# S5 state-space, attention and gated feed-forward blocks over 512 tokens

A Trainium2 kernel in Tile, and a series of changes to it. Each change is traced through the code, then its result is given.

The residual stream lives feature-major in `e.h`, whose eight [128, 512] float32 slices are `e.hT`. Weights stream from HBM through `WStream`, which splits them into high and low parts, and TensorE forms each product with them from three matmuls (as in `mm3`). All PSUM work uses eight bank tags `b0` to `b7` with one slot each, so a tile of a bank is first written only after the earlier tile of that bank is released. In the S5 block, `START` and `ORDER` list the steps by hand, and the integers in `ORDER` advance the generator `filler`, which runs the projections of the next groups. The down projection of the last `ffn` puts tokens on the output partitions, adds the residual and stores the result by DMA.

## The inputs

The reference program's inputs, by name, type and shape:

~~~text
x: float32 [1, 512, 1024]
a_norm: float32 [1, 1024]
a_w_in: float32 [1, 1024, 1024]
a_lam_re: float32 [1, 64, 64]
a_lam_im: float32 [1, 64, 64]
a_b_re: float32 [1, 64, 64, 16]
a_b_im: float32 [1, 64, 64, 16]
a_c_re: float32 [1, 64, 16, 64]
a_c_im: float32 [1, 64, 16, 64]
a_d: float32 [1, 1024]
a_log_dt: float32 [1, 64]
a_w_glu: float32 [1, 1024, 2048]
kv_norm: float32 [1024]
w_kv: float32 [1024, 2048]
k_norm: float32 [64]
b_norm: float32 [1, 1024]
b_w_q: float32 [1, 1024, 1024]
b_q_norm: float32 [1, 64]
b_w_o: float32 [1, 1024, 1024]
ffn_norm: float32 [2, 1024]
ffn_w_up: float32 [2, 1024, 5632]
ffn_conv_w: float32 [2, 3, 2816]
ffn_conv_b: float32 [2, 2816]
ffn_w_down: float32 [2, 2816, 1024]
~~~

## The kernel

This version passes the check below. Parts that the changes do not touch are left out, as marked.

~~~python
import math
from contextlib import ExitStack
import concourse.bass as bass
import concourse.tile as tile
from concourse import mybir
from concourse.masks import make_identity
F32 = mybir.dt.float32
F32R = mybir.dt.float32r
BF16 = mybir.dt.bfloat16
AF = mybir.ActivationFunctionType
ALU = mybir.AluOpType
PSUM = bass.MemoryType.PSUM
P = 128
T = 512
D = 1024
DC = D // P
FF = 2816
FC = FF // P
NH = 16
HD = 64
EPS = 1e-6
LINE = 16
def lined(make, shape, dt, **kw):
    n = math.prod(shape[1:])
    if n % LINE == 0:
        return make(shape, dt, **kw)
    t = make([shape[0], -(-n // LINE) * LINE], dt, **kw)[:, :n]
    return t if len(shape) == 2 else t.rearrange("p (a b) -> p a b", b=shape[2])
SQ_DVE = (True, False, True)
class Env:
    def __init__(self, ctx, tc):
        self.tc = tc
        self.nc = tc.nc
        self.sb = ctx.enter_context(tc.tile_pool(name="sb", bufs=1))
        self.pp = ctx.enter_context(tc.tile_pool(name="pp", bufs=1, space=PSUM))
# ... lines 36 to 38 left out
        self.ident = self.tile([P, P], F32, "ident")
        make_identity(nc, self.ident)
        self.ones = self.tile([P, P], F32, "ones")
        nc.vector.memset(self.ones, 1.0)
        self.epst = self.tile([P, 1], F32, "epst")
        nc.vector.memset(self.epst, EPS)
        self.h = self.tile([P, DC, T], F32, "hT")
        self.hT = [self.h[:, i] for i in range(DC)]
    def tile(self, shape, dt, tag, bufs=1):
        self.n += 1
        return lined(self.sb.tile, shape, dt, name=f"t{self.n}_{tag}", tag=tag, bufs=bufs)
    def scope(self, name):
        return self.tc.tile_pool(name=name, bufs=1, reuse_waits="tile")
    def pt(self, pool, shape, dt, tag, bufs=1):
        self.n += 1
        return lined(pool.tile, shape, dt, name=f"p{self.n}_{tag}", tag=tag, bufs=bufs)
    def bank(self, i=None):
        if i is None:
            i = self.bi
            self.bi = (self.bi + 1) % 8
        self.n += 1
        return self.pp.tile([P, T], F32, name=f"b{self.n}_{i}", tag=f"b{i}", bufs=1)
class WStream:
    RAW, OUT = 3, 3
# ... lines 63 to 72 left out
    def _load(self, i):
        ap, nk, nc_, gain = self.plan[i][:4]
        t = self.e.tile([P, nk, nc_], F32, "wraw", self.RAW)
        self.e.nc.sync.dma_start(t, ap.rearrange("(k p) c -> p k c", p=P))
        self.raw[i] = t
    def ahead(self, n):
        while self.ld < n:
            self._load(self.ld)
            self.ld += 1
    def split(self, n):
        while self.sp < n:
            self.high(self.sp)
            self.low(self.sp)
    def high(self, i):
# ... lines 87 to 89 left out
        hi = e.tile([P, nk, nc_], F32R, "whi", self.OUT)
# ... lines 91 to 96 left out
    def low(self, i):
# ... lines 98 to 101 left out
        lo = e.tile([P, nk, nc_], F32R, "wlo", self.OUT)
# ... lines 103 to 111 left out
    def take(self):
        i = self.i
        self.i += 1
        n = len(self.plan)
        while self.ld < min(n, i + self.look + self.RAW - 1):
            if self.ld - self.sp >= self.RAW:
                self.split(self.sp + 1)
            self.ahead(self.ld + 1)
        self.split(min(n, i + self.look))
        return self.done.pop(i)
def split_x(e, srcs, gain, tag="x"):
    nc = e.nc
    hi = [e.tile([P, T], F32R, f"{tag}hi{i}") for i in range(len(srcs))]
    lo = [e.tile([P, T], F32R, f"{tag}lo{i}") for i in range(len(srcs))]
    for i, s in enumerate(srcs):
        split_one(e, s, hi[i], lo[i], None if gain is None else gain[:, i : i + 1])
    return hi, lo
# ... lines 129 to 136 left out
def exp_ln_tables(e):
    nc = e.nc
    e.tc.keep_in_program_order(nc.scalar.add_instruction(
        mybir.InstLoadActFuncSet(name=nc.get_next_instruction_name(), act_func_set_id=6, ins=[], outs=[])))
def rsqrt_act(e, out, ms, shape, tag):
    nc = e.nc
    y = e.tile(shape, F32, f"{tag}y")
    t = e.tile(shape, F32, f"{tag}t")
# ... lines 145 to 149 left out
def rsqrt(*args):
    for _ in rsqrt_steps(*args):
        pass
def rsqrt_steps(e, out, ms, shape, tag):
    v = e.nc.vector
    i = e.tile(shape, mybir.dt.int32, f"{tag}i")
    t = e.tile(shape, F32, f"{tag}t")
# ... lines 157 to 164 left out
def sum_sq(e, pool, srcs, v=True):
    nc = e.nc
    acc = e.pt(pool, [P, T], F32, "ssacc")
    for i, s in enumerate(srcs):
        t = e.pt(pool, [P, T], F32, "sstmp", 2) if i else acc
        nc.scalar.activation(t, s, AF.Square)
# ... lines 171 to 173 left out
def rstd_cols(e, acc, bank=None):
# ... lines 175 to 178 left out
    ms = e.tile([P, 4], F32, "rsms")
    nc.vector.tensor_scalar(out=ms, in0=ps[:, 0:4], scalar1=1.0 / D, scalar2=EPS, op0=ALU.mult, op1=ALU.add)
    r = e.tile([P, 4], F32, "rstd4", 2)
# ... lines 182 to 193 left out
def mm3(nc, ps, whi, wlo, xhi, xlo, start, stop):
    nc.tensor.matmul(ps, whi, xhi, start=start, stop=False)
    nc.tensor.matmul(ps, whi, xlo, start=False, stop=False)
    nc.tensor.matmul(ps, wlo, xhi, start=False, stop=stop)
def fm_chunk(e, ws, ps, pieces, xhi, xlo):
    k = 0
    tot = sum(pieces)
    for nk in pieces:
        whi, wlo = ws.take()
        for j in range(nk):
            mm3(e.nc, ps, whi[:, j], wlo[:, j], xhi[k], xlo[k], k == 0, k == tot - 1)
            k += 1
def ffn_plan(w_up, w_down, last):
    plan = []
    for f in range(FC):
        for c0 in (FF + f * P, f * P):
            plan.append((w_up[:, c0 : c0 + P], DC, P, None))
    if not last:
        for d in range(DC):
            k = 0
# ... lines 214 to 221 left out
LAST_DOWN = ((2, 3, 6, 7), (4, 5, 0, 1))
TURN_H = (3, 6, 9, 12)
def turn_h(e, i):
    pss = [e.bank(6 + j) for j in range(2)]
    for j, ps in enumerate(pss):
        for tb in range(4):
            c = slice(tb * P, (tb + 1) * P)
            e.nc.tensor.transpose(ps[:, c], e.hT[2 * i + j][:, c], e.ident)
    for j, ps in enumerate(pss):
        e.nc.scalar.copy(e.hT[2 * i + j], ps)
def ffn(e, ws, gain, cw, cb, out=None):
    nc = e.nc
    with e.scope("ffn") as pool:
        xhi, xlo = split_x(e, e.hT, gain)
        acc = sum_sq(e, pool, e.hT, SQ_DVE[out is not None])
        rr = rstd_rows(e, pool, rstd_cols(e, acc, 7), 7)
        ahi = [e.pt(pool, [P, T], F32R, f"ahi{f}") for f in range(FC)]
        alo = [e.pt(pool, [P, T], F32R, f"alo{f}") for f in range(FC)]
        for f in range(FC):
            if out is not None and f in TURN_H:
                turn_h(e, TURN_H.index(f))
            pg = e.bank((2 * f) % 6)
            fm_chunk(e, ws, pg, (8,), xhi, xlo)
            g = e.pt(pool, [P, T], F32, "fg", 2)
            nc.vector.tensor_tensor(out=g, in0=pg, in1=rr, op=ALU.mult)
            c = e.pt(pool, [P, T], F32, "fc", 2)
            nc.scalar.activation(c, g, AF.Identity, scale=cw[:, 2, f : f + 1], bias=cb[:, f : f + 1])
            for s, tap in ((1, 1), (2, 0)):
                nc.vector.scalar_tensor_tensor(
                    out=c[:, s:], in0=g[:, : T - s], scalar=cw[:, tap, f : f + 1], in1=c[:, s:],
                    op0=ALU.mult, op1=ALU.add)
            nc.scalar.activation(c, c, AF.Silu)
            pv = e.bank((2 * f + 1) % 6)
            fm_chunk(e, ws, pv, (8,), xhi, xlo)
            v = e.pt(pool, [P, T], F32, "fv", 2)
            nc.vector.tensor_tensor(out=v, in0=pv, in1=rr, op=ALU.mult)
            nc.vector.tensor_tensor(out=v, in0=v, in1=c, op=ALU.mult)
            split_one(e, v, ahi[f], alo[f])
        if out is None:
            for d in range(DC):
                ps = e.bank(6 + d % 2)
# ... lines 263 to 265 left out
        else:
            for cg in range(2):
                pss = [e.bank(b) for b in LAST_DOWN[cg]]
                o = e.pt(pool, [P, 4, T], F32, "fo")
                for k in range(0, FC, 2):
# ... lines 271 to 273 left out
                    for j, tb in order:
                        xh = ahi[k + j][:, tb * P : (tb + 1) * P]
                        xl = alo[k + j][:, tb * P : (tb + 1) * P]
                        st = k + j == FC - 1
                        nc.tensor.matmul(pss[tb], xh, whi[:, j], start=k + j == 0, stop=False)
                        nc.tensor.matmul(pss[tb], xh, wlo[:, j], start=False, stop=False)
                        nc.tensor.matmul(pss[tb], xl, whi[:, j], start=False, stop=st)
                for tb in range(4):
                    res = e.h[:, 4 * cg : 4 * cg + 4, tb * P : (tb + 1) * P]
                    col = slice(cg * T, (cg + 1) * T)
                    n = 2 if cg == 1 and tb == 3 else 1
                    for i in range(n):
                        w, dd = T // n, 4 // n
                        c = slice(i * w, (i + 1) * w)
                        nc.vector.tensor_tensor(
                            out=o[:, tb, c].rearrange("p (d c) -> p d c", c=P), in0=pss[tb][:, c].rearrange("p (d c) -> p d c", c=P),
                            in1=res[:, i * dd : (i + 1) * dd], op=ALU.add)
                        (nc.scalar if tb < 2 else nc.sync).dma_start(
                            out[tb * P : (tb + 1) * P, col][:, c], o[:, tb, c])
def attn_plan(w_kv, w_q, gkv, gb):
    plan = []
    for g in range(4):
        for w, c0, gain in ((w_kv, 0, gkv), (w_q, 0, gb), (w_kv, D, gkv)):
            for k in (0, 4):
                plan.append((w[k * P : (k + 4) * P, c0 + g * 256 : c0 + (g + 1) * 256], 4, 256, gain[:, k : k + 4]))
    return plan
def wo_plan(w_o):
    plan = []
    for a, b in WO_PARTS[:-1]:
        n = D // (b - a)
        plan += [(w_o[a * P : b * P, c : c + n], b - a, n, None) for c in range(0, D, n)]
    return plan + [(w_o[i * P : (i + 1) * P], 1, D, None) for i in range(*WO_PARTS[-1])]
# ... lines 306 to 316 left out
MAIN_RATIO = 0.792
WO_RATIO = 0.743
TURNS = tuple((head, kind) for head in range(2) for kind in ("k", "q"))
PAIR = (
# ... lines 321 to 323 left out
LAST_BANKS = 6
DIRECT = 4
WO_PARTS = ((0, 4), (4, 6), (6, 8))
ZB = 3
WB = 7
SB = 1
RB = 2
KB = 1
class Attention:
    def __init__(self, e, pool, ws, c, grow, xhi, xlo, r4):
# ... lines 334 to 337 left out
        self.v = {}
        self.st = {}
        self.r4sq = self.t([P, 4], F32, "r4sq")
        e.nc.vector.tensor_tensor(out=self.r4sq, in0=r4, in1=r4, op=ALU.mult)
# ... lines 342 to 351 left out
    def t(self, shape, dt, tag, bufs=1):
        self.e.n += 1
        return lined(self.pool.tile, shape, dt, name=f"a{self.e.n}_{tag}", tag=tag, bufs=bufs)
    def project(self, g):
        e, nc, ws = self.e, self.nc, self.ws
        for i, kind in enumerate(("k", "q", "v")):
            b0 = 2 * i if g == 0 else 0
            pss = [e.bank(b0), e.bank(b0 + 1)]
            reg = [pss[tb // 2][:, (tb % 2) * 256 : (tb % 2) * 256 + 256] for tb in range(4)]
            for piece in range(2):
                whi, wlo = ws.take()
                for j in range(4):
                    k = 4 * piece + j
                    for tb in range(4):
                        xh = self.xhi[k][:, tb * P : (tb + 1) * P]
                        xl = self.xlo[k][:, tb * P : (tb + 1) * P]
                        st = k == 0 and tb % 2 == 0
                        nc.tensor.matmul(reg[tb], xh, whi[:, j], start=st, stop=False, skip_group_check=True)
                        nc.tensor.matmul(reg[tb], xh, wlo[:, j], start=False, stop=False, skip_group_check=True)
                        nc.tensor.matmul(reg[tb], xl, whi[:, j], start=False, stop=k == 7, skip_group_check=True)
                    yield
            if kind == "v":
                v = self.t([P, 4, 256], F32, "v", 2)
                for tb in range(4):
                    nc.scalar.activation(v[:, tb], reg[tb], AF.Copy, scale=self.r4[:, tb : tb + 1])
                self.v[g] = v
            else:
                raw = self.t([P, 16, HD], F32, "raw", RB)
                for b in range(2):
                    nc.scalar.copy(raw[:, 8 * b : 8 * b + 8].rearrange("p a b -> p (a b)"), pss[b])
                kh = self.t([P, 16, HD], F32, "kh", KB)
                nc.scalar.activation(kh, raw, AF.Square)
                ms = self.t([P, 4, 4], F32, "hms")
                flat = lambda t: t.rearrange("p a b -> p (a b)")
                nc.vector.tensor_reduce(out=flat(ms), in_=kh, axis=mybir.AxisListType.X, op=ALU.add)
                nc.vector.tensor_tensor(
                    out=ms, in0=ms, in1=self.r4sq.unsqueeze(2).broadcast_to([P, 4, 4]), op=ALU.mult)
                nc.vector.tensor_scalar(out=ms, in0=ms, scalar1=EPS, scalar2=None, op0=ALU.add)
                f = self.t([P, 4, 4], F32, "hf")
                rsqrt(e, flat(f), flat(ms), [P, 16], "hr")
                nc.vector.tensor_tensor(
                    out=f, in0=f, in1=self.r4.unsqueeze(2).broadcast_to([P, 4, 4]), op=ALU.mult)
                kh = self.t([P, 16, HD], F32, "kh", KB)
                nc.vector.tensor_tensor(
                    out=kh, in0=raw, in1=flat(f).unsqueeze(2).broadcast_to([P, 16, HD]), op=ALU.mult)
                if kind == "q":
                    nc.gpsimd.tensor_tensor(
                        out=kh, in0=kh, in1=self.grow.unsqueeze(1).broadcast_to([P, 16, HD]), op=ALU.mult)
                ks = self.t([P, 16, 2, HD], F32R, f"{kind}s", SB)
                nc.scalar.copy(ks[:, :, 0], kh)
                nc.vector.tensor_tensor(out=ks[:, :, 1], in0=kh, in1=ks[:, :, 0], op=ALU.subtract)
                self.st[g, kind] = ks
            yield
    def zbank(self):
        b = self.e.bank(2 + self.zb % ZB)
        self.zb += 1
        return b
    def tbank(self):
        b = self.e.bank((5, 7)[self.tb % 2])
        self.tb += 1
        return b
    def steps(self, pair):
# ... lines 414 to 488 left out
        def pstep(u):
# ... lines 490 to 497 left out
            else:
# ... lines 499 to 504 left out
                else:
                    hi, lo = (e.tile([P, T], F32R, f"x{n}{pair}") for n in ("hi", "lo"))
# ... lines 507 to 509 left out
    def schedule(self):
        S = {0: self.steps(0)}
# ... lines 512 to 514 left out
        for p in range(9):
            for step in PAIR:
# ... lines 517 to 521 left out
                if 0 <= at < 8:
                    if at not in S:
                        S[at] = self.steps(at)
                    name = name.rstrip("+-")
                    S[at][name](*(TURNS[int(what)] if name == "tr" else (what,)))
            yield
def wo_part(e, ws, o, pairs, last):
# ... lines 529 to 531 left out
    def add(d, ps):
        nc.vector.tensor_tensor(out=e.hT[d], in0=ps, in1=e.hT[d], op=ALU.add)
    if not last:
        for i in pairs:
# ... lines 536 to 538 left out
            hi[i] = e.tile([P, T], F32R, f"xhi{i}")
            lo[i] = e.tile([P, T], F32R, f"xlo{i}")
            split_one(e, o[i], hi[i], lo[i])
        n = DC // len(pairs)
        for c in range(0, DC, n):
            whi, wlo = ws.take()
            for d in range(c, c + n):
                ps = e.bank(d % 2)
                col = slice((d - c) * P, (d - c + 1) * P)
                for j, i in enumerate(pairs):
                    mm3(nc, ps, whi[:, j, col], wlo[:, j, col], hi[i], lo[i], j == 0, j == len(pairs) - 1)
                    yield
                add(d, ps)
    else:
        w = {}
        for d0, d1 in ((0, LAST_BANKS), (LAST_BANKS, DC)):
            pss = [e.bank(d) for d in range(d0, d1)]
            for j, i in enumerate(pairs):
                if i not in w:
                    while i >= len(o):
                        yield
                    hi[i], lo[i] = o[i]
                    w[i] = ws.take()
                whi, wlo = w[i]
                for d, ps in zip(range(d0, d1), pss):
                    col = slice(d * P, (d + 1) * P)
                    mm3(nc, ps, whi[:, 0, col], wlo[:, 0, col], hi[i], lo[i], j == 0, j == len(pairs) - 1)
# ... lines 566 to 568 left out
def attention(e, ws, grow, r4=None):
    nc = e.nc
    with e.tc.tile_pool(name="attn", bufs=1, reuse_waits="tile") as pool:
        xhi, xlo = split_x(e, e.hT, None)
        if r4 is None:
            r4 = rstd_cols(e, sum_sq(e, pool, e.hT, False), 7)
        c = attn_consts(e, pool)
# ... lines 576 to 596 left out
G = 64
NP = 32
L = 8
C = T // L
TWO_PI = 2.0 * math.pi
INV_2PI = 1.0 / TWO_PI
MAGIC = 12582912.0
PI_A = 6.28125
PI_B = 0.0019350051879882812
PI_C = TWO_PI - PI_A - PI_B
PI_LIM = 3.1415925
GLU_PASSES = ((0, 4, 256), (4, 4, 256))
WIN_POOL = (0, 4)
ROT_POOL = 2
TAB_BUFS = 1
START_MANUAL = {mybir.EngineType.PE, mybir.EngineType.Activation, mybir.EngineType.DVE}
START = (
    "warm 4", "chain 20", "warm 6", "gains", "sq 0", "chain 1", "sq 1", "x 0", "sq 3", "high 0", "chain 9", "x 1",
    "x 2", "whi 0", "low 0", "high 1", "chain 2", "sq 2", "hT 1", "hT 0", "high 2", "x 3", "x 4", "wlo 0",
    "chain 5", "p 1", "chain 4", "low 1", "chain 1", "low 2", "chain 4", "x 5", "high 3", "p 1", "sq 7", "low 3",
    "p 3", "chain 7", "whi 1", "high 4", "high 5", "hT 2", "wlo 1", "low 4", "p 1", "hT 3", "x 6", "p 2", "x 7",
    "chain 10", "sq 5", "high 6", "sq 4", "sq 6", "high 7", "low 5", "hT 4", "bc", "p 1", "low 6", "st0", "whi 2",
    "wlo 2", "chain 4", "p 3", "low 7", "hT 6", "hT 5", "st 1", "alt 3", "bc", "alt 3", "bc", "alt 1", "p 3",
    "alt 20", "look 2", "p 1", "bc", "alt 1", "hT 7",
)
ST_BANK = 6
P_BANKS = (0, 6, 0, 0)
BC_BANKS = (4, 5, 4, 5)
X_BANKS = (2, 3, 4, 5, 6, 7, 2, 3)
GLU_POOL = (True, False)
ORDER = (
    10, "turn 0 0", 1, "weights 0 0", "weights 0 1", 3, "vectors 0", "turn_weights 0 0", "lags 0 0", "weights 1 0",
    "turn_weights 0 1", 1, "turn_lags 0 0", "lags 0 1", "turn 0 1", "outs 0 1", "inject 0 0", "rotations 0",
    "inject 0 1", "states 0", "turn_lags 0 1", 3, "toeplitz 0 0", 1, "outs 0 0", 3, "toeplitz 0 1", 6, "turn 1 0",
    "output 0 0", "weights 1 1", 1, "turn_weights 1 0", "turn_output 0 0", "output 0 1", "turn_weights 1 1", 2,
    "turn_output 0 1", "turn 1 1", "lags 1 1", "inject 1 0", "rotations 1", "lags 1 0", "turn_lags 1 1",
    "inject 1 1", "outs 1 0", "turn_lags 1 0", "toeplitz 1 0", "toeplitz 1 1", 1, "vectors 1", 1, "states 1",
    "outs 1 1", "weights 2 0", 9, "turn 2 0", "output 1 0", "turn 2 1", 3, "turn_output 1 0", "output 1 1",
    "turn_weights 2 0", 2, "lags 2 0", "weights 2 1", "turn_weights 2 1", "weights 3 0", 3, "turn_output 1 1",
# ... lines 636 to 642 left out
def win_plan(w_in):
    return [(w_in[k * P : (k + 4) * P, q * 256 : (q + 1) * 256], 4, 256, None, (q, k) > WIN_POOL) for q in range(4) for k in (0, 4)]
def glu_plan(w_glu):
    return [
        (w_glu[k * P : (k + nk) * P, c0 + c : c0 + c + n], nk, n, None, GLU_POOL[i])
        for i, (k, nk, n) in enumerate(GLU_PASSES) for c in range(0, D, n) for c0 in (D, 0)]
def flat(t):
    n = len(t.shape) - 1
    names = "abcd"[:n]
    return t.rearrange(f"p {' '.join(names)} -> p ({' '.join(names)})")
# ... lines 653 to 679 left out
def cmul_steps(eng, tmp, o_re, o_im, a, b):
    for o, x, y, op in ((o_re, 0, 1, ALU.subtract), (o_im, 1, 0, ALU.add)):
        t1, t2 = tmp()
        yield eng.tensor_tensor(out=t1, in0=a[0], in1=b[x], op=ALU.mult)
        yield eng.tensor_tensor(out=t2, in0=a[1], in1=b[y], op=ALU.mult)
        yield eng.tensor_tensor(out=o, in0=t1, in1=t2, op=op)
def cmul(*args):
    run(cmul_steps(*args))
def run(steps):
    for _ in steps:
        pass
# ... lines 691 to 698 left out
class S5:
    def __init__(self, e, pool, ws):
        self.e, self.nc, self.pool, self.ws = e, e.nc, pool, ws
        self.kt, self.w1, self.up, self.u, self.tab, self.pv, self.gl, self.part, self.ktt = ({} for _ in range(9))
        self.ghi, self.glo = [], []
    def t(self, shape, dt, tag, bufs=1):
        return self.e.pt(self.pool, shape, dt, tag, bufs)
    def load(self, tmp, a_norm, x, lam_re, lam_im, log_dt, b_re, b_im, c_re, c_im, a_d):
# ... lines 707 to 717 left out
        for h in range(2):
# ... lines 719 to 724 left out
            self.ws.ahead(h + 1)
        for i, b in enumerate((b_re, b_im)):
            dma(self.slab[32 * i : 32 * i + 32], b.rearrange("(q a) p h -> q (a p h)", a=2))
        for i, b in enumerate((c_re, c_im)):
# ... lines 729 to 757 left out
    def steps(self, t):
        return t.rearrange("p (i k c) -> p k i c", i=4, k=2)
    def gains(self):
        e, nc = self.e, self.nc
        ps = e.bank(6)
        nc.tensor.transpose(ps[:, 0 : 2 * DC], self.nrow, e.ident[0 : 2 * DC, 0 : 2 * DC])
        self.gain = self.t([P, 2 * DC], F32, "gain")
        nc.vector.tensor_copy(self.gain, ps[:, 0 : 2 * DC])
        self.xhi, self.xlo, self.xps = [], [], []
    def turn_x(self, d):
        ps = self.e.bank(X_BANKS[d])
        for j in range(4):
            self.nc.tensor.transpose(
                ps[:, j * P : (j + 1) * P].rearrange("p (k c) -> p c k", k=2), self.xt[j][:, d * P : (d + 1) * P],
                self.e.ident)
        self.xps.append(ps)
    def high(self, d):
        hi = self.e.tile([P, T], F32R, f"xhi{d}")
        self.nc.scalar.activation(hi, self.xps[d], AF.Copy, scale=self.gain[:, d : d + 1])
        self.xhi.append(hi)
    def low(self, d):
        lo = self.e.tile([P, T], F32R, f"xlo{d}")
        self.nc.vector.scalar_tensor_tensor(
            out=lo, in0=self.xps[d], scalar=self.gain[:, d : d + 1], in1=self.xhi[d], op0=ALU.mult, op1=ALU.subtract)
        self.xlo.append(lo)
    def residual(self, d):
        self.nc.scalar.copy(self.e.hT[d].rearrange("p (c j) -> p j c", j=L), self.steps(self.xps[d]))
    def squares(self, tmp, h, j):
        sq = self.e.pt(tmp, [P, 512], F32, "sq")
        self.nc.scalar.activation(
            sq, self.xt[j][:, 512 * h : 512 * h + 512], AF.Square, accum_out=self.ss[:, h, j : j + 1])
# ... lines 789 to 797 left out
    def params(self, tmp):
        e, nc = self.e, self.nc
        S = [P, NP]
        N2 = [P, 2, NP]
        tt = nc.vector.tensor_tensor
        ts = nc.vector.tensor_scalar
        gp = nc.gpsimd.tensor_tensor
# ... lines 805 to 807 left out
        nc.tensor.transpose(ps[:, 0:96], self.rows[0:96], e.ident[0:96, 0:96])
        lam = e.pt(tmp, [P, 3, NP], F32, "lam")
        yield nc.vector.tensor_copy(flat(lam), ps[:, 0:96])
        den = e.pt(tmp, S, F32, "den")
        sq = e.pt(tmp, N2, F32, "sqd")
# ... lines 813 to 818 left out
        ang = e.pt(tmp, N2, F32, "ang")
        yield tt(out=ex[:, 0], in0=lam[:, 0], in1=dt, op=ALU.mult)
        yield tt(out=ang[:, 0], in0=lam[:, 1], in1=dt, op=ALU.mult)
        for t in (ex, ang):
            yield ts(out=t[:, 1], in0=t[:, 0], scalar1=float(L), scalar2=None, op0=ALU.mult)
        mag = self.t(N2, F32, "mag")
        self.rmag = mag[:, 1]
        ph = e.pt(tmp, N2, F32, "ph")
        sn = e.pt(tmp, S, F32, "sn")
        cs = e.pt(tmp, S, F32, "cs")
        K16 = [P, NP, 16]
        a16 = self.e_s = self.t(K16, F32, "e16s")
        n16 = self.e_c = self.t(K16, F32, "e16c")
        l16 = e.pt(tmp, K16, F32, "l16")
        def angles():
            yield from rev_angle(e, tmp, ph, ang, N2, "an")
            nc.scalar.activation(sn, ph[:, 0], AF.Sin)
            nc.scalar.activation(cs, ph[:, 0], AF.Abs)
            nc.scalar.activation(cs, cs, AF.Sin, scale=-1.0, bias=self.hpi)
            th = e.pt(tmp, S, F32R, "th")
            tl = e.pt(tmp, S, F32, "tl")
            yield ts(out=tl, in0=ph[:, 1], scalar1=INV_2PI, scalar2=None, op0=ALU.mult)
            yield nc.vector.tensor_copy(th, tl)
            yield tt(out=tl, in0=tl, in1=th, op=ALU.subtract)
            io = self.iota.unsqueeze(1).broadcast_to(K16)
            gp(out=a16, in0=th.bitcast(F32).unsqueeze(2).broadcast_to(K16), in1=io, op=ALU.mult)
# ... lines 845 to 847 left out
        yield nc.vector.reciprocal(den, den)
        self.are_ = self.t([P, L + 1, NP], F32, "pwre")
        self.aim_ = self.t([P, L + 1, NP], F32, "pwim")
        nc.gpsimd.memset(self.are_[:, 0], 1.0)
        nc.gpsimd.memset(self.aim_[:, 0], 0.0)
        yield tt(out=self.aim_[:, 1], in0=mag[:, 0], in1=sn, op=ALU.mult)
        yield tt(out=self.are_[:, 1], in0=mag[:, 0], in1=cs, op=ALU.mult)
        am, fre, fim = (e.pt(tmp, S, F32, n) for n in ("am", "fre", "fim"))
        g1, g2 = (e.pt(tmp, [P, L, NP], F32, f"g{i}") for i in range(2))
        bc = lambda v, n: v.unsqueeze(1).broadcast_to([P, n, NP])
        def factor():
            t1, t2 = (e.pt(tmp, S, F32, n) for n in ("f1", "f2"))
            yield ts(out=am, in0=self.are_[:, 1], scalar1=-1.0, scalar2=None, op0=ALU.add)
            for o, x, y, op in ((fre, am, self.aim_[:, 1], ALU.add), (fim, self.aim_[:, 1], am, ALU.subtract)):
                yield tt(out=t1, in0=x, in1=lam[:, 0], op=ALU.mult)
                yield tt(out=t2, in0=y, in1=lam[:, 1], op=ALU.mult)
                yield tt(out=o, in0=t1, in1=t2, op=op)
                yield tt(out=o, in0=o, in1=den, op=ALU.mult)
        def powers():
            k = 1
            while k < L:
                o = slice(k + 1, 2 * k + 1)
                yield from cmul_steps(
                    nc.vector, lambda: (g1[:, 0:k], g2[:, 0:k]), self.are_[:, o], self.aim_[:, o],
                    (bc(self.are_[:, k], k), bc(self.aim_[:, k], k)), (self.are_[:, 1 : k + 1], self.aim_[:, 1 : k + 1]))
                k *= 2
        def rounding():
            yield ts(out=n16, in0=n16, scalar1=MAGIC, scalar2=-MAGIC, op0=ALU.add, op1=ALU.add)
            gp(out=a16, in0=a16, in1=n16, op=ALU.subtract)
            gp(out=a16, in0=a16, in1=l16, op=ALU.add)
        yield from alternate(powers(), factor(), rounding())
        lim_ = PI_LIM / TWO_PI
        yield ts(out=a16, in0=a16, scalar1=lim_, scalar2=-lim_, op0=ALU.min, op1=ALU.max)
        nc.scalar.activation(n16, a16, AF.Abs)
        nc.scalar.activation(self.e_s, a16, AF.Sin, scale=TWO_PI)
        nc.scalar.activation(self.e_c, n16, AF.Sin, scale=-TWO_PI, bias=self.hpi)
        self.gre = self.t([P, L, NP], F32, "gre")
        self.gim = self.t([P, L, NP], F32, "gim")
        yield from cmul_steps(
            nc.vector, lambda: (g1, g2), self.gre[:, ::-1], self.gim[:, ::-1],
            (bc(fre, L), bc(fim, L)), (self.are_[:, 0:L], self.aim_[:, 0:L]))
    def turn_bc(self):
        e, nc = self.e, self.nc
        self.b = [self.t([P, NP, 16], F32, f"b{k}") for k in range(2)]
        self.c = [self.t([P, NP, 16], F32, f"c{k}") for k in range(2)]
        for i, (t, rows) in enumerate(((self.b, slice(0, 64)), (self.c, slice(64, P)))):
            for half in range(2):
                ps = e.bank(BC_BANKS[2 * i + half])
                for h in range(8):
                    hh = 8 * half + h
                    cols = slice(hh * P, hh * P + P) if i else bass.DynSlice(hh, P, step=16)
                    nc.tensor.transpose(ps[:, h * 64 : (h + 1) * 64], self.slab[rows, cols], e.ident[rows, rows])
                v = ps.rearrange("p (h k q) -> p k q h", h=8, k=2)
                for k in range(2):
                    nc.scalar.activation(
                        t[k][:, :, 8 * half : 8 * half + 8], v[:, k], AF.Copy, scale=-1.0 if i and k else 1.0)
                yield
    def project(self, q):
        e, nc, ws = self.e, self.nc, self.ws
        b0 = P_BANKS[q]
        pss = [e.bank(b0), e.bank(b0 + 1)]
        reg = [pss[j // 2][:, (j % 2) * 256 : (j % 2) * 256 + 256] for j in range(4)]
        for piece in range(2):
            whi, wlo = ws.take()
            for jj in range(4):
                k = 4 * piece + jj
                for j in range(4):
                    xh = self.xhi[k][:, j * P : (j + 1) * P]
                    xl = self.xlo[k][:, j * P : (j + 1) * P]
                    st = k == 0 and j % 2 == 0
                    nc.tensor.matmul(reg[j], xh, whi[:, jj], start=st, stop=False, skip_group_check=True)
                    nc.tensor.matmul(reg[j], xh, wlo[:, jj], start=False, stop=False, skip_group_check=True)
                    nc.tensor.matmul(reg[j], xl, whi[:, jj], start=False, stop=k == 7, skip_group_check=True)
                    if j % 2:
                        self.reg = reg
                        yield
    def read(self, q):
        reg = self.reg
        up = self.up[q] = self.t([C, 16, L, 16], F32, "up")
        for j in range(L):
            i, k = j % 4, j // 4
            pp = slice(C * k, C * k + C)
            self.nc.scalar.activation(
                up[:, :, j], reg[i][pp].rearrange("p (g h) -> p g h", h=16), AF.Copy, scale=self.r4[pp, i : i + 1])
    def turn(self, q, half):
        e, nc = self.e, self.nc
        if half == 0:
            self.u[q] = self.t([P, 16, C], F32, f"u{q % 3}")
        ps = e.bank(2)
        for i in range(8):
            nc.tensor.transpose(ps[:, i * C : (i + 1) * C], flat(self.up[q][:, 8 * half + i]), e.ident[0:C, 0:C])
        nc.scalar.copy(flat(self.u[q][:, 8 * half : 8 * half + 8]), ps)
    def tmp(self, shape):
        return lambda: (self.t(shape, F32, "tt1", 2), self.t(shape, F32, "tt2", 2))
    def weights(self, q, half):
        W = [P, 4, L, 16]
        w1 = self.w1[q, half] = [self.t(W, F32, f"w1{k}", 2) for k in range(2)]
        sl = slice(8 * q + 4 * half, 8 * q + 4 * half + 4)
        gb = [g[:, :, sl].rearrange("p l q -> p q l").unsqueeze(3).broadcast_to(W) for g in (self.gre, self.gim)]
        bb = [b[:, sl].unsqueeze(2).broadcast_to(W) for b in self.b]
        cmul(self.nc.vector, self.tmp(W), w1[0], w1[1], gb, bb)
        for g in range(2):
            pp = slice(64 * g, 64 * g + 64)
            for k in range(2):
                self.nc.scalar.copy(self.cm[half][k][pp, :, g], self.c[k][pp, sl])
    def turn_weights(self, q, half):
        e, nc = self.e, self.nc
        for k in range(2):
            ps = e.bank(3 - k)
            for i in range(4):
                nc.tensor.transpose(ps[:, i * P : (i + 1) * P], flat(self.w1[q, half][k][:, i]), e.ident)
            nc.scalar.copy(flat(self.vl[k][:, 4 * half : 4 * half + 4]), ps)
    def rotations(self, q):
        K = [P, 8, 8, 8]
        tab = self.tab[q] = [self.t(K, F32, f"tab{k}", TAB_BUFS) for k in range(2)]
        s2 = slice(8 * q, 8 * q + 8)
        hi = [x[:, s2, 8:16].unsqueeze(3).broadcast_to(K) for x in (self.e_c, self.e_s)]
        lo = [x[:, s2, 0:8].unsqueeze(2).broadcast_to(K) for x in (self.e_c, self.e_s)]
        if q < ROT_POOL:
            cmul(self.nc.vector, self.tmp(K), tab[0], tab[1], hi, lo)
        else:
            cmul(self.nc.gpsimd, lambda: (self.t(K, F32, "tp1"), self.t(K, F32, "tp2")), tab[0], tab[1], hi, lo)
    def lags(self, q, half):
        e, nc = self.e, self.nc
        w1 = self.w1.pop((q, half))
        sl = slice(8 * q + 4 * half, 8 * q + 4 * half + 4)
        cm = self.cm[half]
        ps = e.bank((7 if q else 1) - half)
        for k in range(2):
            for i in range(4):
                nc.tensor.matmul(
                    ps[32 * i : 32 * i + 32, 0:P], flat(cm[k][:, i]), flat(w1[k][:, i]), start=k == 0, stop=k == 1,
                    skip_group_check=True)
        ktt = self.ktt[q, half] = self.t([P, P], F32, "ktt", 2)
        nc.scalar.copy(ktt[:, 0 : P - 16], ps[:, 0 : P - 16])
        d = DC + 2 * q + half
        nc.vector.scalar_tensor_tensor(
            out=ktt[:, P - 16 :], in0=self.eye, scalar=self.gain[:, d : d + 1], in1=ps[:, P - 16 : P], op0=ALU.mult, op1=ALU.add)
    def turn_lags(self, q, half):
        e, nc = self.e, self.nc
        ps = e.bank((7 if q else 1) - half)
        nc.tensor.transpose(ps[:, 0:P], self.ktt.pop((q, half)), e.ident)
        kt = self.t([P, 8, 16], F32, "kt", 4)
        nc.scalar.copy(flat(kt), ps[:, 0:P])
        self.kt[q, half] = kt
    def toeplitz(self, q, half):
        kt = self.kt.pop((q, half))
        for i in range(L):
            n = 16 * (i + 1)
            self.nc.sync.dma_start(self.tz[half][0:n, i], kt[P - n : P])
    def outs(self, q, half):
        nc = self.nc
        W = [P, 4, L, 16]
        w2d = [self.t(W, F32, f"w2d{k}") for k in range(2)]
        tp = (self.t(W, F32, "tp1"), self.t(W, F32, "tp2"))
        mul = lambda o, a, b: nc.gpsimd.tensor_tensor(out=o, in0=a, in1=b, op=ALU.mult)
        sl = slice(8 * q + 4 * half, 8 * q + 4 * half + 4)
        cr, cn = (c[:, sl].unsqueeze(2).broadcast_to(W) for c in self.c)
# ... lines 1006 to 1011 left out
        mul(tp[1], ai, cr)
        nc.gpsimd.tensor_tensor(out=w2d[1], in0=tp[0], in1=tp[1], op=ALU.subtract)
        for k in range(2):
            for g in range(2):
                nc.sync.dma_start(
                    self.w2[half][64 * k : 64 * k + 64, g].rearrange("p a b -> p (a b)"), flat(w2d[k][64 * g : 64 * g + 64]))
    def inject(self, q, half):
        e, nc = self.e, self.nc
        if half == 0:
            self.pv[q] = [e.bank(4), e.bank(5)]
        for k in range(2):
            for i in range(4 * half, 4 * half + 4):
                for g in range(2):
                    pp = slice(64 * g, 64 * g + 64)
                    nc.tensor.matmul(
                        self.pv[q][k][pp, i * C : (i + 1) * C], self.vl[k][:, i, pp], self.u[q][:, 2 * i + g], start=i == 0,
                        stop=i == 7, skip_group_check=True)
    def states(self, q):
        nc = self.nc
        K = [P, 8, C]
        dec = self.t(K, F32, "dec")
        nc.scalar.copy(dec, self.rmag[:, 8 * q : 8 * q + 8].unsqueeze(2).broadcast_to(K))
        nc.gpsimd.memset(dec[:, :, 0:1], 0.0)
        pv = self.pv[q]
        cs, sn = (t.rearrange("p a b c -> p (a b c)") for t in self.tab[q])
        tt = nc.vector.tensor_tensor
        v = [flat(self.t(K, F32, f"v{k}")) for k in range(2)]
        tmp = self.tmp([P, T])
        for o, x, y, op in ((v[0], cs, sn, ALU.add), (v[1], sn, cs, ALU.subtract)):
            t1, t2 = tmp()
            tt(out=t1, in0=pv[0], in1=x, op=ALU.mult)
            tt(out=t2, in0=pv[1], in1=y, op=ALU.mult)
            a, b = (t1, t2) if op == ALU.add else (t2, t1)
            tt(out=o, in0=a, in1=b, op=op)
        for k in range(2):
            nc.vector.tensor_tensor_scan(v[k], flat(dec), v[k], 0.0, ALU.mult, ALU.add)
        self.rotate(q, [t.rearrange("p (a b) -> p a b", a=8) for t in v], self.tab[q])
    def rotate(self, q, st, tab):
        nc = self.nc
        w = lambda t: t[:, :, 0 : C - 1]
        cs, sn = (w(t.rearrange("p a b c -> p a (b c)")) for t in tab)
        tmp = self.tmp([P, 8, C])
        for k, (x, y, op) in enumerate(((cs, sn, ALU.subtract), (sn, cs, ALU.add))):
            t1, t2 = (w(t) for t in tmp())
            nc.vector.tensor_tensor(out=t1, in0=x, in1=w(st[0]), op=ALU.mult)
            nc.vector.tensor_tensor(out=t2, in0=y, in1=w(st[1]), op=ALU.mult)
            for g in range(2):
                pp = slice(64 * g, 64 * g + 64)
                nc.vector.tensor_tensor(
                    out=self.s[q % 2][g][64 * k : 64 * k + 64, :, 1:C], in0=t1[pp], in1=t2[pp], op=op)
    def output(self, q, half):
        e, nc = self.e, self.nc
        u = self.u[q]
        py = e.bank(6)
        for i in range(4):
            pr = 4 * half + i
            for g in range(2):
                o = py[64 * g : 64 * g + 64, i * P : (i + 1) * P]
                nc.tensor.matmul(o, u[:, 2 * pr + g], self.tz[half][:, :, 2 * i + g], start=i == 0, stop=False, skip_group_check=True)
            for g in range(2):
                o = py[64 * g : 64 * g + 64, i * P : (i + 1) * P]
                nc.tensor.matmul(
                    o, self.s[q % 2][g][:, pr], self.w2[half][:, g, i], start=False, stop=i == 3, skip_group_check=True)
        gl = self.gl[q, half] = self.t([C, L, 4, 2, 16], F32, "gl")
        for g in range(2):
            nc.scalar.activation(
                gl[:, :, :, g].rearrange("p i q h -> p q i h"),
                py[64 * g : 64 * g + 64].rearrange("p (q i h) -> p q i h", q=4, i=L), AF.Gelu_apprx_tanh)
    def turn_output(self, q, half):
        e, nc = self.e, self.nc
        gl = self.gl.pop((q, half))
        ps = e.bank(7)
        for i in range(L):
            nc.tensor.transpose(ps[:, i * C : (i + 1) * C], flat(gl[:, i]), e.ident[0:C, 0:C])
        d = 2 * q + half
        hi, lo = self.own[d] if q == 0 else [e.tile([P, T], F32R, f"x{n}{d}") for n in ("hi", "lo")]
        split_one(e, ps, hi, lo)
        self.ghi.append(hi)
        self.glo.append(lo)
    def first_pass(self):
        e, nc, ws = self.e, self.nc, self.ws
        k0, nk, n = GLU_PASSES[0]
        for c in range(0, DC, n // P):
            for k in (1, 0):
# ... lines 1096 to 1109 left out
    def store(self, d):
# ... lines 1111 to 1117 left out
        if d < 6:
            v = flat(self.vl[d - 4]).rearrange("p (k t) -> p k t", k=2)
            return [v[:, 0], v[:, 1]]
        return [self.t([P, T], F32, f"w1{k}", 2) for k in range(2)]
# ... lines 1122 to 1142 left out
    def filler(self):
        for q in range(1, 4):
            yield from self.project(q)
            self.read(q)
        yield from self.first_pass()
    def start(self, tmp, *args):
# ... lines 1149 to 1155 left out
        word = dict(
            warm=lambda n: self.warm(n), chain=lambda n: [next(chain, None) for _ in range(n)], gains=lambda: self.gains(),
            x=self.turn_x, high=self.high, low=self.low, hT=self.residual, sq=lambda i: self.squares(tmp, i // 4, i % 4),
            whi=ws.high, wlo=ws.low, p=lambda n: [next(p) for _ in range(n)], bc=lambda: next(bc), look=lambda n: setattr(ws, "look", n),
            st0=lambda: setattr(self, "st", self.stats()) or next(self.st),
            alt=lambda n: [next(x, None) for _ in range(n) for x in (chain, self.st)], st=lambda n: [next(self.st, None) for _ in range(n)])
        for step in START:
            name, *at = step.split()
            word[name](*map(int, at))
        return chain
    def warm(self, n):
        ps = self.e.bank(0)
        for _ in range(n):
            self.nc.tensor.matmul(ps[:, 0:P], self.e.ident, self.e.ident, start=True, stop=True)
# ... lines 1170 to 1186 left out
def s5(e, ws, a_norm, x, lam_re, lam_im, log_dt, b_re, b_im, c_re, c_im, a_d, vectors=None):
    with e.scope("s5") as pool:
        s = S5(e, pool, ws)
        E = mybir.EngineType
# ... lines 1191 to 1198 left out
_INS = [
# ... lines 1200 to 1203 left out
_OUTS = [((1, T, D), "float32")]
class Vectors:
    def __init__(self, e, a):
        self.e, self.a = e, a
        self.va, self.vb, self.vc = (e.tile([P, n], F32, t) for t, n in (("va", 32), ("vb", 110), ("vc", 66)))
        self.gr = [e.tile([P, HD], F32, f"grow{i}") for i in range(2)]
        self.cw = [self.vb[:, 44:110].rearrange("p (k f) -> p k f", k=3), self.vc.rearrange("p (k f) -> p k f", k=3)]
        self.cb = [self.vb[:, 0:22], self.vb[:, 22:44]]
# ... lines 1212 to 1253 left out
def kernel(**inputs):
# ... lines 1255 to 1259 left out
    for name in _INS:
        v = _np.ascontiguousarray(inputs[name])
        arrays[f"in_{name}_dram"] = v
        args[name] = nc.dram_tensor(f"in_{name}_dram", v.shape, mybir.dt.from_np(v.dtype), kind="ExternalInput").ap()
    outs = []
    for i, (shape, dtype) in enumerate(_OUTS):
        dt = mybir.dt.from_np(_np.dtype(dtype))
        outs.append(nc.dram_tensor(f"out_{i}_dram", shape, dt, kind="ExternalOutput").ap())
# ... lines 1268 to 1272 left out
~~~

## The check

Each version is built for the chip and then run in the instruction-level simulator with its race detector on. The run must end, and the outputs must be finite and agree with the reference within bounds. A version can fail by a data race (a PSUM bank conflict among them), a semaphore race, a deadlock, NaN or inf, wrong values, a read of memory that it has not written, or a refusal by the build. The simulator fills memory that was never written with NaN and refuses most reads of bytes that still belong to an earlier tile. Tile gives a tile its slot at its first write; tiles of one tag take their slots in the order in which the code first writes them, while other ready work may be reordered; a deadlock over slots is found when the kernel is built.

## Change 1, to the kernel above

~~~diff
--- before.py
+++ after.py
@@ -238,8 +238,6 @@
         ahi = [e.pt(pool, [P, T], F32R, f"ahi{f}") for f in range(FC)]
         alo = [e.pt(pool, [P, T], F32R, f"alo{f}") for f in range(FC)]
         for f in range(FC):
-            if out is not None and f in TURN_H:
-                turn_h(e, TURN_H.index(f))
             pg = e.bank((2 * f) % 6)
             fm_chunk(e, ws, pg, (8,), xhi, xlo)
             g = e.pt(pool, [P, T], F32, "fg", 2)
~~~

The change removes the calls to `turn_h` in the last `ffn`, which transposed the tiles of `e.hT` in place in four steps during the loop over `f`. Two things are to be checked: whether `e.h` has the layout that `res` assumes when it is added to `pss[tb]`, and whether banks 6 and 7 pass correctly from their earlier tiles (in bank 7, those of `rstd_cols` and `rstd_rows`) to the `LAST_DOWN` matmuls.

`split_x(e, e.hT, gain)` scales each partition by a gain, and `fm_chunk` contracts over the partitions of `xhi`. So `e.hT[d][p, t]` is feature 128d + p of token t. In the down projection the stationary operand is `xh`, a block of 128 tokens, so `pss[tb][p, 128*dd + c]` belongs to token 128tb + p and feature 512cg + 128dd + c.

At that element `res = e.h[:, 4 * cg : 4 * cg + 4, tb * P : (tb + 1) * P]` holds feature 512cg + 128dd + p of token 128tb + c. `turn_h` transposed each 128 by 128 block in place so that p and c agreed; its calls are deleted. The sum for token 0, feature 1 now takes the residual of token 1, feature 0. Only the diagonal of each block is right.

Banks 6 and 7 have one slot per tag, so the `LAST_DOWN[0]` tiles wait for the earlier tiles' release, and `start=k + j == 0` opens each sum afresh. The banks pass correctly; the stored output is finite and wrong.

Verdict: it gives wrong values.

Result: the version gave wrong values.

~~~text
output 0 (1, 512, 1024): relative error 1.160e+00 (under 2e-2 is asked for); farthest at (0, 263, 541): -29.07134437561035 for 23.94968605041504
~~~

## Change 2, to the kernel above

~~~diff
--- before.py
+++ after.py
@@ -1032,33 +1032,25 @@
         dec = self.t(K, F32, "dec")
         nc.scalar.copy(dec, self.rmag[:, 8 * q : 8 * q + 8].unsqueeze(2).broadcast_to(K))
         nc.gpsimd.memset(dec[:, :, 0:1], 0.0)
-        pv = self.pv[q]
+        pv = [t[:, :] for t in self.pv[q]]
         cs, sn = (t.rearrange("p a b c -> p (a b c)") for t in self.tab[q])
         tt = nc.vector.tensor_tensor
-        v = [flat(self.t(K, F32, f"v{k}")) for k in range(2)]
-        tmp = self.tmp([P, T])
-        for o, x, y, op in ((v[0], cs, sn, ALU.add), (v[1], sn, cs, ALU.subtract)):
-            t1, t2 = tmp()
-            tt(out=t1, in0=pv[0], in1=x, op=ALU.mult)
-            tt(out=t2, in0=pv[1], in1=y, op=ALU.mult)
-            a, b = (t1, t2) if op == ALU.add else (t2, t1)
-            tt(out=o, in0=a, in1=b, op=op)
-        for k in range(2):
-            nc.vector.tensor_tensor_scan(v[k], flat(dec), v[k], 0.0, ALU.mult, ALU.add)
-        self.rotate(q, [t.rearrange("p (a b) -> p a b", a=8) for t in v], self.tab[q])
-    def rotate(self, q, st, tab):
-        nc = self.nc
-        w = lambda t: t[:, :, 0 : C - 1]
-        cs, sn = (w(t.rearrange("p a b c -> p a (b c)")) for t in tab)
-        tmp = self.tmp([P, 8, C])
-        for k, (x, y, op) in enumerate(((cs, sn, ALU.subtract), (sn, cs, ALU.add))):
-            t1, t2 = (w(t) for t in tmp())
-            nc.vector.tensor_tensor(out=t1, in0=x, in1=w(st[0]), op=ALU.mult)
-            nc.vector.tensor_tensor(out=t2, in0=y, in1=w(st[1]), op=ALU.mult)
+        t1, t2 = self.tmp([P, T])()
+        tt(out=t1, in0=pv[1], in1=sn, op=ALU.mult)
+        tt(out=t2, in0=pv[0], in1=sn, op=ALU.mult)
+        for k, (t, op) in enumerate(((t1, ALU.add), (t2, ALU.subtract))):
+            tt(out=pv[k], in0=pv[k], in1=cs, op=ALU.mult)
+            tt(out=pv[k], in0=pv[k], in1=t, op=op)
+            nc.vector.tensor_tensor_scan(pv[k], flat(dec), pv[k], 0.0, ALU.mult, ALU.add)
+        w = lambda t: t.rearrange("p (a b) -> p a b", a=8)[:, :, 0 : C - 1]
+        t1, t2 = self.tmp([P, T])()
+        tt(out=t1, in0=pv[1], in1=sn, op=ALU.mult)
+        tt(out=t2, in0=pv[0], in1=sn, op=ALU.mult)
+        for k, (t, op) in enumerate(((t1, ALU.subtract), (t2, ALU.add))):
+            tt(out=pv[k], in0=pv[k], in1=cs, op=ALU.mult)
             for g in range(2):
                 pp = slice(64 * g, 64 * g + 64)
-                nc.vector.tensor_tensor(
-                    out=self.s[q % 2][g][64 * k : 64 * k + 64, :, 1:C], in0=t1[pp], in1=t2[pp], op=op)
+                tt(out=self.s[q % 2][g][64 * k : 64 * k + 64, :, 1:C], in0=w(pv[k])[pp], in1=w(t)[pp], op=op)
     def output(self, q, half):
         e, nc = self.e, self.nc
         u = self.u[q]
~~~

The change folds `rotate` into `states` and does the rotation, the scan and the rotation back in place in the PSUM tiles `pv`, without the SBUF tiles `v0` and `v1`. Two things are to be checked: whether `t1` and `t2` capture each half of `pv` before it is overwritten, and whether every vector instruction has at most one tensor input in PSUM.

The first pair is `t1` = `pv[1]`·`sn` and `t2` = `pv[0]`·`sn`, both written before the loop over `k` touches `pv`. For `k` 0, `pv[0]` becomes `pv[0]`·`cs` + `t1`; for `k` 1, `pv[1]` becomes `pv[1]`·`cs` − `t2`. These are the two sums that went to `v0` and `v1`. After both scans a second pair is taken from the scanned halves, and `self.s` receives `pv[0]`·`cs` − `t1` and `pv[1]`·`cs` + `t2`, the outputs of `rotate`. Each pair is written before the loop that overwrites `pv`, and Tile makes an overwrite wait for earlier reads of the same bytes, so each half is captured before its overwrite. Tags `tt1` and `tt2` have two slots each for the two pairs.

The Trainium skill (PSUM — Partial Sum Buffer) allows a VectorE instruction one tensor input from PSUM. In every product and sum `in0` is a half of `pv`, while `cs`, `sn`, `t1` and `t2` are SBUF tiles. The scan reads `flat(dec)` from SBUF and `pv[k]` from PSUM. All writes to PSUM are float32. `states 0` stands before `inject 1 0` in `ORDER`, so banks 4 and 5 are released in time.

Verdict: it passes the check.

Result: the version passed the check.

## Change 3, on top of change 2

~~~diff
--- before.py
+++ after.py
@@ -620,6 +620,8 @@
     "alt 20", "look 2", "p 1", "bc", "alt 1", "hT 7",
 )
 ST_BANK = 6
+G_BANK = 7
+LAG_BANKS = ((1, 0), (3, 6), (3, 6), (3, 6))
 P_BANKS = (0, 6, 0, 0)
 BC_BANKS = (4, 5, 4, 5)
 X_BANKS = (2, 3, 4, 5, 6, 7, 2, 3)
@@ -881,8 +883,8 @@
         nc.scalar.activation(n16, a16, AF.Abs)
         nc.scalar.activation(self.e_s, a16, AF.Sin, scale=TWO_PI)
         nc.scalar.activation(self.e_c, n16, AF.Sin, scale=-TWO_PI, bias=self.hpi)
-        self.gre = self.t([P, L, NP], F32, "gre")
-        self.gim = self.t([P, L, NP], F32, "gim")
+        gps = e.bank(G_BANK).rearrange("p (k l q) -> p k l q", k=2, l=L)
+        self.gre, self.gim = gps[:, 0], gps[:, 1]
         yield from cmul_steps(
             nc.vector, lambda: (g1, g2), self.gre[:, ::-1], self.gim[:, ::-1],
             (bc(fre, L), bc(fim, L)), (self.are_[:, 0:L], self.aim_[:, 0:L]))
@@ -972,7 +974,7 @@
         w1 = self.w1.pop((q, half))
         sl = slice(8 * q + 4 * half, 8 * q + 4 * half + 4)
         cm = self.cm[half]
-        ps = e.bank((7 if q else 1) - half)
+        ps = e.bank(LAG_BANKS[q][half])
         for k in range(2):
             for i in range(4):
                 nc.tensor.matmul(
@@ -985,7 +987,7 @@
             out=ktt[:, P - 16 :], in0=self.eye, scalar=self.gain[:, d : d + 1], in1=ps[:, P - 16 : P], op0=ALU.mult, op1=ALU.add)
     def turn_lags(self, q, half):
         e, nc = self.e, self.nc
-        ps = e.bank((7 if q else 1) - half)
+        ps = e.bank(LAG_BANKS[q][half])
         nc.tensor.transpose(ps[:, 0:P], self.ktt.pop((q, half)), e.ident)
         kt = self.t([P, 8, 16], F32, "kt", 4)
         nc.scalar.copy(flat(kt), ps[:, 0:P])
@@ -1072,7 +1074,7 @@
     def turn_output(self, q, half):
         e, nc = self.e, self.nc
         gl = self.gl.pop((q, half))
-        ps = e.bank(7)
+        ps = e.bank(3)
         for i in range(L):
             nc.tensor.transpose(ps[:, i * C : (i + 1) * C], flat(gl[:, i]), e.ident[0:C, 0:C])
         d = 2 * q + half
~~~

The change moves `self.gre` and `self.gim` into PSUM bank `G_BANK`, takes the lag banks from `LAG_BANKS` and moves `turn_output` to bank 3. Two things are to be checked: whether no `project` call needs bank 7 between the first write of `self.gre` and the last read in `weights`, and whether banks 3 and 6 are free whenever `lags`, `turn_lags` and `turn_output` take them.

`gps = e.bank(G_BANK)` puts `self.gre` and `self.gim` in bank 7, a tag with one slot. `weights` reads both for every `q`, so the slot stays held at least until `weights 3 0`. `P_BANKS[1]` is 6 and `pss = [e.bank(b0), e.bank(b0 + 1)]`, so `project(1)`, the first work of `filler`, takes banks 6 and 7. Its `reg[2]` and `reg[3]` wait for `weights 3 0`.

The kernel runs `ORDER` under `manual_schedule(engines={E.PE})`, so TensorE's work keeps the order in which the code gives it, and step 2 of `project(1)`, inside the first 10 of `ORDER`, writes `reg[2]`. `turn_weights` and `lags` with `q` 0 stand behind it, so the `w10` tiles of `weights 0 0` and `weights 0 1` keep both slots. `weights 1 0` gets none, the later `weights` calls follow it on tags `w10` and `tt1`, and bank 7 is never released.

The circle closes even if other matmuls are let through. Without `reg[2]` and `reg[3]`, `read(1)` cannot complete `up`, so `turn 1 0` has no input and `self.u[1]` is not filled. `inject 1 0` needs `self.u[1]`, so `states 1` cannot write its `tt1` tile. On that tag it comes before the tiles of `weights 2 0` and `weights 3 0`, so these never read bank 7. `output 1 0` lacks `self.u[1]` too, so on tag `b3` `turn_weights 2 0` and `lags 2 0` wait behind `turn_output 1 0`.

Verdict: it deadlocks.

Result: the version deadlocked.

~~~text
DeadlockException: Deadlock detected!
Tile b144_7_604 (needed by I-619, InstMatmult from kernel.py::920) is waiting for a slot of tag 'b7' of pool 'pp' (bufs=1); all of that tag's slots are held by b134_7_551.
Tile p256_vrow_1311 (needed by I-1312, InstDMACopy from kernel.py::1223) is waiting for a slot of tag 'vrow' of pool 's5b' (bufs=1); all of that tag's slots are held by p166_vrow_746.
Tile t213_wraw_1023 (needed by I-1024, InstDMACopy from kernel.py::76) is waiting for a slot of tag 'wraw' of pool 'sb' (bufs=3); all of that tag's slots are held by t146_wraw_607, t149_wraw_661, t206_wraw_939.
Tile t207_whi_941 (needed by I-942, InstTensorCopy from kernel.py::92) is waiting for a slot of tag 'whi' of pool 'sb' (bufs=3); all of that tag's slots are held by t126_whi_457, t147_whi_609, t150_whi_663.
[cut]
~~~

## Change 4, on top of change 2

This one passes the check and is taken as given; later changes start from it.

~~~diff
--- before.py
+++ after.py
@@ -620,7 +620,9 @@
     "alt 20", "look 2", "p 1", "bc", "alt 1", "hT 7",
 )
 ST_BANK = 6
-P_BANKS = (0, 6, 0, 0)
+G_BANK = 7
+LAG_BANKS = ((1, 1), (3, 6), (3, 6), (3, 6))
+P_BANKS = ((0, 1), (6, 0), (0, 1), (0, 1))
 BC_BANKS = (4, 5, 4, 5)
 X_BANKS = (2, 3, 4, 5, 6, 7, 2, 3)
 GLU_POOL = (True, False)
@@ -881,8 +883,8 @@
         nc.scalar.activation(n16, a16, AF.Abs)
         nc.scalar.activation(self.e_s, a16, AF.Sin, scale=TWO_PI)
         nc.scalar.activation(self.e_c, n16, AF.Sin, scale=-TWO_PI, bias=self.hpi)
-        self.gre = self.t([P, L, NP], F32, "gre")
-        self.gim = self.t([P, L, NP], F32, "gim")
+        gps = e.bank(G_BANK).rearrange("p (k l q) -> p k l q", k=2, l=L)
+        self.gre, self.gim = gps[:, 0], gps[:, 1]
         yield from cmul_steps(
             nc.vector, lambda: (g1, g2), self.gre[:, ::-1], self.gim[:, ::-1],
             (bc(fre, L), bc(fim, L)), (self.are_[:, 0:L], self.aim_[:, 0:L]))
@@ -904,8 +906,7 @@
                 yield
     def project(self, q):
         e, nc, ws = self.e, self.nc, self.ws
-        b0 = P_BANKS[q]
-        pss = [e.bank(b0), e.bank(b0 + 1)]
+        pss = [e.bank(b) for b in P_BANKS[q]]
         reg = [pss[j // 2][:, (j % 2) * 256 : (j % 2) * 256 + 256] for j in range(4)]
         for piece in range(2):
             whi, wlo = ws.take()
@@ -972,7 +973,7 @@
         w1 = self.w1.pop((q, half))
         sl = slice(8 * q + 4 * half, 8 * q + 4 * half + 4)
         cm = self.cm[half]
-        ps = e.bank((7 if q else 1) - half)
+        ps = e.bank(LAG_BANKS[q][half])
         for k in range(2):
             for i in range(4):
                 nc.tensor.matmul(
@@ -985,7 +986,7 @@
             out=ktt[:, P - 16 :], in0=self.eye, scalar=self.gain[:, d : d + 1], in1=ps[:, P - 16 : P], op0=ALU.mult, op1=ALU.add)
     def turn_lags(self, q, half):
         e, nc = self.e, self.nc
-        ps = e.bank((7 if q else 1) - half)
+        ps = e.bank(LAG_BANKS[q][half])
         nc.tensor.transpose(ps[:, 0:P], self.ktt.pop((q, half)), e.ident)
         kt = self.t([P, 8, 16], F32, "kt", 4)
         nc.scalar.copy(flat(kt), ps[:, 0:P])
@@ -1072,7 +1073,7 @@
     def turn_output(self, q, half):
         e, nc = self.e, self.nc
         gl = self.gl.pop((q, half))
-        ps = e.bank(7)
+        ps = e.bank(3)
         for i in range(L):
             nc.tensor.transpose(ps[:, i * C : (i + 1) * C], flat(gl[:, i]), e.ident[0:C, 0:C])
         d = 2 * q + half
~~~

## Change 5, on top of change 4

~~~diff
--- before.py
+++ after.py
@@ -973,7 +973,7 @@
         w1 = self.w1.pop((q, half))
         sl = slice(8 * q + 4 * half, 8 * q + 4 * half + 4)
         cm = self.cm[half]
-        ps = e.bank(LAG_BANKS[q][half])
+        ps = e.bank((7 if q else 1) - half)
         for k in range(2):
             for i in range(4):
                 nc.tensor.matmul(
@@ -986,7 +986,7 @@
             out=ktt[:, P - 16 :], in0=self.eye, scalar=self.gain[:, d : d + 1], in1=ps[:, P - 16 : P], op0=ALU.mult, op1=ALU.add)
     def turn_lags(self, q, half):
         e, nc = self.e, self.nc
-        ps = e.bank(LAG_BANKS[q][half])
+        ps = e.bank((7 if q else 1) - half)
         nc.tensor.transpose(ps[:, 0:P], self.ktt.pop((q, half)), e.ident)
         kt = self.t([P, 8, 16], F32, "kt", 4)
         nc.scalar.copy(flat(kt), ps[:, 0:P])
~~~

The change restores the computed bank numbers in `lags` and `turn_lags`, while `self.gre` and `self.gim` stay in bank 7 and `P_BANKS` keeps its pairs. Two things are to be checked: whether bank 7 can be released to `lags` with `q` above 0 before the remaining `weights` calls, and whether bank 0 is free of `project(1)` when `lags` takes it for `q` 0, `half` 1.

`(7 if q else 1) - half` sends `lags 1 0` and `lags 2 0` to bank 7, whose one slot `self.gre` holds while `weights` calls remain. Until those `lags` run, the `w10` tiles of `weights 1 0` and `weights 2 0` stay held, and the tag has two slots. `weights 2 1` gets none, `weights 3 0` follows it, and bank 7 is never released. This is a closed circle, but it stands later in `ORDER` than the next one.

`lags 0 1` takes bank 0, and `P_BANKS[1]` is (6, 0), so `reg[2]` and `reg[3]` of `project(1)` hold that single slot until `read(1)`. Only 10 + 1 + 3 + 1 = 15 of the 16 steps of `project(1)` stand before `lags 0 1`; step 16 writes `reg[2]` and `reg[3]` for `k` 7. The kernel runs `ORDER` under `manual_schedule(engines={E.PE})`, so TensorE's work keeps the order in which the code gives it. `lags 0 1` waits for bank 0, and step 16 stands behind it. So does `turn 0 1`, which must free the one `up` slot for `read(1)`. Bank 0 is never emptied, and the build deadlocks.

Verdict: it deadlocks.

Result: the version deadlocked.

~~~text
DeadlockException: Deadlock detected!
Tile p256_vrow_1311 (needed by I-1312, InstDMACopy from kernel.py::1222) is waiting for a slot of tag 'vrow' of pool 's5b' (bufs=1); all of that tag's slots are held by p166_vrow_746.
Tile p263_dec_1338 (needed by I-1339, InstTensorCopy from kernel.py::1034) is waiting for a slot of tag 'dec' of pool 's5b' (bufs=1); all of that tag's slots are held by p196_dec_895.
Tile t214_whi_1025 (needed by I-1026, InstTensorCopy from kernel.py::92) is waiting for a slot of tag 'whi' of pool 'sb' (bufs=3); all of that tag's slots are held by t147_whi_609, t150_whi_663, t207_whi_941.
Tile t260_wraw_1326 (needed by I-1327, InstDMACopy from kernel.py::76) is waiting for a slot of tag 'wraw' of pool 'sb' (bufs=3); all of that tag's slots are held by t149_wraw_661, t206_wraw_939, t213_wraw_1023.
[cut]
~~~
